# A change to a kernel

A Trainium2 kernel in Tile for eight cores. Each change is traced through the code before it is run; then its result is given, and at the end why.

## The inputs

From the reference program:

~~~python
D_MODEL = 1024
BATCH = 1
SEQ = 1024
DEPTH = 2
GRID_W = 64
CTX_LEN = 256
ATTN_HEADS = 4
ATTN_HEAD_DIM = 64
ATTN_V_DIM = 2 * ATTN_HEAD_DIM
ATTN_WIDTH = ATTN_HEADS * ATTN_V_DIM
QK_WIDTH = ATTN_HEADS * 2 * ATTN_HEAD_DIM
POOL_WINDOWS = (2, 4, 8, 16)
POOL_WIDTH = D_MODEL // 4
POOL_GROUP = POOL_WIDTH // len(POOL_WINDOWS)
CONV_WIDTH = D_MODEL // 4
CONV_KERNEL = 31
CONV_PAD = CONV_KERNEL // 2
MIX_WIDTH = ATTN_WIDTH + POOL_WIDTH + CONV_WIDTH
IN_WIDTH = 2 * QK_WIDTH + ATTN_WIDTH + POOL_WIDTH + 2 * CONV_WIDTH
SPLITS = (QK_WIDTH, 2 * QK_WIDTH, 2 * QK_WIDTH + ATTN_WIDTH,
          2 * QK_WIDTH + ATTN_WIDTH + POOL_WIDTH,
          2 * QK_WIDTH + ATTN_WIDTH + POOL_WIDTH + CONV_WIDTH)
FFN_HIDDEN = ((8 * D_MODEL + 3 * 256 - 1) // (3 * 256)) * 256
ROPE_THETA = 10000.0
EPS = 1e-6
BLOCK_Q = 128
kernel_name = "hybrid_diffattn_pool_conformer_dit"
~~~

The reference program's inputs, by name, type and shape, before any split over the cores:

~~~text
x: bfloat16 [1, 1024, 1024]
c: bfloat16 [1, 1024]
ctx: bfloat16 [1, 256, 1024]
c_ctx: bfloat16 [1024]
w_mod: bfloat16 [2, 1024, 6144]
b_mod: bfloat16 [2, 6144]
norm1_g: bfloat16 [2, 1024]
w_in: bfloat16 [2, 1024, 2304]
q_norm_g: bfloat16 [2, 64]
k_norm_g: bfloat16 [2, 64]
lambda_q1: bfloat16 [2, 64]
lambda_k1: bfloat16 [2, 64]
lambda_q2: bfloat16 [2, 64]
lambda_k2: bfloat16 [2, 64]
subln_g: bfloat16 [2, 128]
pool_w: bfloat16 [2, 4, 64, 64]
pool_scale: bfloat16 [2, 256]
conv_dw_w: bfloat16 [2, 31, 256]
conv_dw_b: bfloat16 [2, 256]
conv_ln_g: bfloat16 [2, 256]
conv_ln_b: bfloat16 [2, 256]
w_out: bfloat16 [2, 1024, 1024]
norm2_g: bfloat16 [2, 1024]
w_ffn_in: bfloat16 [2, 1024, 5632]
w_ffn_out: bfloat16 [2, 2816, 1024]
~~~

## The kernel

This version passes the check below. Parts that the changes do not touch are left out, as marked.

~~~python
import math
import numpy as np
import concourse.bass as bass
from concourse import mybir
F32 = mybir.dt.float32
F16 = mybir.dt.float16
BF = mybir.dt.bfloat16
ACT = mybir.ActivationFunctionType
OP = mybir.AluOpType
AX = mybir.AxisListType
ALL8 = ("core_a", "core_b", "hbm")
GROUPS = [list(range(8))]
NT = 160
# ... lines 14 to 20 stand in the diff
        "ctx": (None, ALL8, None),
        "w_mod": (None, None, ALL8),
        "b_mod": (None, ALL8),
    }
def _tables():
# ... lines 26 to 36 left out
    S = sin[:, pair].T * sign[:, None]
    tab = np.zeros((8, 128, 640), np.float32)
    wins = [[2, 4], [8, 16]]
    for r in range(8):
# ... lines 41 to 43 left out
        for ch in range(2):
            for hf in range(2):
                w = wins[ch][hf]
                for (off, n, L) in ((8, 128, 1024), (152, 32, 256)):
                    tt = r * n + np.arange(n)
                    lo = np.clip(tt - w // 2, 0, L)
# ... lines 50 to 53 left out
def kernel(tc, ins, outs):
    nc = tc.nc
    V, S, G, T = nc.vector, nc.scalar, nc.gpsimd, nc.tensor
# ... lines 57 to 60 left out
    with ExitStack() as es:
        K = es.enter_context(tc.sbuf_pool(name="const", bufs=1))
        W = es.enter_context(tc.sbuf_pool(name="wst", bufs=NRING))
        A = es.enter_context(tc.sbuf_pool(name="act", bufs=1))
        R2 = es.enter_context(tc.sbuf_pool(name="rot", bufs=2))
# ... lines 66 to 73 stand in the diff
                              reason="load behind the send's source")
        crow = K.tile([16, 128], BF, name="crow")
        nc.sync.dma_start(out=crow[0:8, :], in_=ins["c"][0, :].rearrange("(a b) -> a b", b=128))
        nc.sync.dma_start(out=crow[8:16, :], in_=ins["c_ctx"][:].rearrange("(a b) -> a b", b=128))
        eye32 = K.tile([128, 128], F32, name="eye32")
        nc.sync.dma_start(out=eye32[:], in_=eye_d[:, :])
        xrow = A.tile([128, 1024], BF, name="xrow", tag="xr", bufs=2)
# ... lines 81 to 84 left out
        def load_wmod(l):
            src = ins["w_mod"][l].rearrange("(c p) n -> p c n", p=128)
            wmod[l] = []
            for i in range(2):
                t = W.tile([128, 4096], BF, name="ws", tag="ws")
                v = t[:, 0:3072].rearrange("p (a b) -> p a b", b=768)
                for q in range(2):
                    nc.sync.dma_start(out=v[:, 2 * q:2 * q + 2, :], in_=src[:, 4 * i + 2 * q:4 * i + 2 * q + 2, :])
                wmod[l].append(v)
        rowE = K.tile([32, 128], BF, name="rowE")
        rowC = K.tile([124, 128], BF, name="rowC")
        rowD = K.tile([34, 128], BF, name="rowD")
        S.dma_start(out=rowE[0:12, :], in_=ins["b_mod"].rearrange("l (a b) -> (l a) b", b=128))
# ... lines 98 to 103 stand in the diff
        tab = K.tile([128, 640], F32, name="tab_sb")
        lamr = K.tile([128, 2, 4, 64], BF, name="lamr")
# ... lines 106 to 112 stand in the diff
                o += r
            for i, nm in enumerate(("lambda_q1", "lambda_k1", "lambda_q2", "lambda_k2")):
                nc.sync.dma_start(out=lamr[:, :, i, :], in_=ins[nm][:, :].unsqueeze(0).to_broadcast([128, 2, 64]))
            for l in range(2):
                for h in range(2):
                    nc.sync.dma_start(out=pw[h * 64:(h + 1) * 64, l, :, h * 64:(h + 1) * 64],
                                      in_=ins["pool_w"][l].rearrange("(c h) d e -> h d c e", h=2)[h])
        S.preload_act_table_set("natural_log_exp_and_others")
        epsc = K.tile([128, 1], F32, name="epsc")
# ... lines 122 to 124 left out
        def rsq(o, i, bias):
            S.activation(out=o, in_=i, func=ACT.Ln, bias=bias)
            S.activation(out=o, in_=o, func=ACT.Exp, scale=-0.5)
        def sigm(o, i):
            V.tensor_scalar(out=o, in0=i, scalar1=-1.0, scalar2=43.0, op0=OP.mult, op1=OP.min)
            S.activation(out=o, in_=o, func=ACT.Exp)
            S.activation(out=o, in_=o, func=ACT.Ln, bias=onec[:o.shape[0], 0:1])
            S.activation(out=o, in_=o, func=ACT.Exp, scale=-1.0)
        slabs = {}
        def slab(l, key, parts, shape, gate=None):
            t = W.tile([128, 4096], BF, name="ws", tag="ws")
            n = 1
            for d in shape:
                n *= d
            v = t[:, 0:n].rearrange("p (a b) -> p a b", b=shape[1])
            for (sl, s) in parts:
                d = nc.sync.dma_start(out=v[sl] if sl is not None else v, in_=s)
                if gate is not None:
# ... lines 143 to 151 stand in the diff
            win_slab(l, "v", 1024, 512)
            win_slab(l, "ab", 1792, 512)
            win_slab(l, "up", 1536, 256)
        def load_wout(l, gate):
            src = ins["w_out"][l].rearrange("(c p) n -> p c n", p=128)
            for j in range(2):
                slab(l, ("wo", j), [((ALLP, slice(4 * i, 4 * i + 4), ALLP), src[:, 4 * i:4 * i + 4, j * 512:(j + 1) * 512])
                                    for i in range(2)], [8, 512], gate)
        def load_ffn_in(l, js, gate):
            w = ins["w_ffn_in"][l].rearrange("(c p) n -> p c n", p=128)
            for j in js:
                slab(l, ("fi", j), [((ALLP, ALLP, slice(0, 256)), w[:, :, j * 256:(j + 1) * 256]),
                                    ((ALLP, ALLP, slice(256, 512)), w[:, :, 2816 + j * 256:2816 + (j + 1) * 256])], [8, 512], gate)
        def load_ffn_out(l):
            w = ins["w_ffn_out"][l].rearrange("(c p) n -> p c n", p=128)
            if l == 0:
                for j in range(6):
                    n = min(4, 22 - 4 * j)
                    slab(l, ("fo", j), [((ALLP, slice(2 * i, 2 * i + 2), ALLP), w[:, 4 * j + 2 * i:4 * j + 2 * i + 2, :])
                                        for i in range(n // 2)], [n, 1024])
            else:
                for mp in range(4):
                    for hf in range(2):
                        slab(l, ("fo", mp, hf), [(None, w[:, 11 * hf:11 * hf + 11, mp * 256:(mp + 1) * 256])], [11, 256])
        eyeb = K.tile([128, 128], BF, name="eyeb")
        eyeh = K.tile([128, 128], F16, name="eyeh")
        V.tensor_copy(out=eyeb[:], in_=eye32[:])
        ones = {}
        for n in (1024, 256, 128):
            ones[n] = K.tile([128, 128], BF, name=f"ones{n}")
            V.memset(ones[n][:], 1.0 / n)
        ones256h = K.tile([128, 128], F16, name="ones256h")
# ... lines 184 to 191 left out
        V.tensor_copy(out=c32[:], in_=pc[:, 0:16])
# ... lines 193 to 195 left out
        V.tensor_tensor(out=csl[:], in0=cth[:], in1=c32[:], op=OP.mult)
        cs = K.tile([128, 8, 4], F16, name="cs")
        V.tensor_copy(out=cs[:, :, 0:2], in_=csl[:].rearrange("p (d c) -> p c d", d=2))
        V.tensor_tensor(out=cs[:, :, 2:4], in0=csl[:].rearrange("p (d c) -> p c d", d=2), in1=cs[:, :, 0:2], op=OP.subtract)
        V.tensor_copy(out=eyeh[:], in_=eye32[:])
        mod = [K.tile([128, 8, 12], F32, name=f"mod{l}") for l in range(2)]
        modmine = [K.tile([128, 6, 2], F32, name=f"modmine{l}") for l in range(2)]
        def buffers(l):
# ... lines 204 to 211 left out
            d["hs"] = A.tile([128, hf], F16, name=f"hs{l}", tag="hs", bufs=1)
            d["hr"] = A.tile([128, 10, hf], F16, name=f"hr{l}", tag="hr", bufs=1)
# ... lines 214 to 216 left out
        bufs = [buffers(0)]
# ... lines 218 to 223 left out
        def send(dst, src, **kw):
            s = cc.sems[sem_i[0]]
            sem_i[0] += 1
            inc = cc.remote_dma_broadcast_einops(dst, src, remote_sem=s, **kw)
# ... lines 228 to 234 left out
        V.tensor_copy(out=parE[:], in_=ppe[:, 0:32])
        def mods_partial(l):
            pm = psg()
            for j in range(6):
                for c in range(8):
                    T.matmul(pm[:, j * 4:(j + 1) * 4], lhsT=wmod[l][c // 4][:, c % 4, j * 128:(j + 1) * 128], rhs=cs[:, c, :],
                             start=(c == 0), stop=(c == 7))
            pmv = pm[:, 0:24].rearrange("p (j q) -> p j q", q=4)
# ... lines 243 to 254 stand in the diff
        win_slab(0, "up", 1536, 256)
        load_wmod(1)
        xT = A.tile([128, 8, NT], F32, name="xT")
        for half in range(2):
            px = psS()
            pxb = px[:].bitcast(BF)
# ... lines 261 to 267 left out
        class Norm:
            def __init__(self, l, which, n, hl):
                self.l, self.which, self.n, self.hl = l, which, n, hl
                self.sq = A.tile([128, 8, NT], BF, name="xsq", tag="xsq", bufs=1)
# ... lines 272 to 277 left out
            def finish(self, gcol):
                l, which, n, hl = self.l, self.which, self.n, self.hl
                rstd = A.tile([128, NT], F32, name="rstd", tag="rstd", bufs=2)
                rsq(rstd[:, 0:n], self.pm[:, 0:n], epsc[:, 0:1])
                xn = A.tile([128, 8, NT], F32, name="xn", tag="xn", bufs=1)
                h = A.tile([128, 8, NT], F16, name="h", tag="h", bufs=1)
                lo = A.tile([128, 8, NT], F16, name="hlo", tag="hlo", bufs=1) if hl else None
                Am = A.tile([128, 8, 2], F32, name="Am", tag="Am", bufs=2)
# ... lines 286 to 318 left out
        h, hlo = norm.finish(parE[:, 12:20])
        swap = [i ^ 1 for i in range(32)]
        ropeT = []
        def rope_tables(l):
            gsw = K.tile([128, 2], F32, name=f"gsw{l}")
            gq = parE[:, 28 + l:32:2]
            V.stream_shuffle(out=gsw[:], in_=gq, mask=swap)
            rt = K.tile([128, 4, 128], F32, name=f"rope{l}")
            eng = V if l == 0 else G
            for i in (1, 0):
                eng.tensor_scalar(out=rt[:, 2 * i, :], in0=tab[:, 0:128], scalar1=parE[:, 28 + l + 2 * i:29 + l + 2 * i], scalar2=None, op0=OP.mult)
                eng.tensor_scalar(out=rt[:, 2 * i + 1, :], in0=tab[:, 128:256], scalar1=gsw[:, i:i + 1], scalar2=None, op0=OP.mult)
# ... lines 331 to 354 stand in the diff
        lams = K.tile([128, 4], F32, name="lams")
        V.tensor_reduce(out=lams[:], in_=lamp[:], axis=AX.X, op=OP.add)
        lame = K.tile([128, 4], F32, name="lame")
        S.activation(out=lame[:], in_=lams[:], func=ACT.Exp)
        lamc = []
# ... lines 360 to 377 left out
        def qk(l, key, isk, h, lo, n, ps, write):
            w = slabs[(l, key)]
            parts = [h] if lo is None else [h, lo]
            for b in range(2):
                for hh in range(2):
# ... lines 383 to 385 left out
                    for c in range(8):
                        for src in parts:
                            T.matmul(ps[:, b * 512 + hh * NT:b * 512 + hh * NT + n], lhsT=w[:, c, m * 128:(m + 1) * 128],
                                     rhs=src[:, c, 0:n], start=(i == 0), stop=(i == nmm - 1))
                            i += 1
                pv = ps[:, b * 512:b * 512 + 2 * NT].rearrange("p (h t) -> p h t", t=NT)
                sq = R2.tile([128, 2, NT], F16, name="qsq")
                S.activation(out=sq[:, :, 0:n], in_=pv[:, :, 0:n], func=ACT.Square, scale=1.0 / 16)
# ... lines 394 to 411 stand in the diff
            nhl = 2 if full else 1
            streams = [(15, 128, 8, 128), (173, 32, 152, 32)][:2 if full else 1]
            conds = [(0, 0, NX), (1, NX, NT)] if full else [(0, 0, NX)]
            B = bufs[l]
            ks5 = B["ks"][:].rearrange("p (h u) (l t) -> p h u l t", u=2, l=nhl)
# ... lines 417 to 440 stand in the diff
                    t1v = t1[:, hh, :].rearrange("p (u t) -> p u t", u=2)
                    rx = rstd[:, hh, 0:NX].rearrange("p (u t) -> p u t", u=2)
# ... lines 443 to 450 stand in the diff
                        for (d0, d1, s0, s1) in ((0, 64, 0, NX), (64, 80, NX, NT)):
                            yv = y[:, hh, s0:s1].rearrange("p (u t) -> p u t", u=2)
                            S.copy(out=qs5[:, hd, :, 0, d0:d1], in_=yv)
                            last_q[0] = V.tensor_tensor(out=qs5[:, hd, :, 1, d0:d1], in0=yv, in1=qs5[:, hd, :, 0, d0:d1], op=OP.subtract)
            sA, sB = psS(), psS()
            qk(l, "k", 1, h, hlo, NT, sA, wr_k)
            send(B["kr"][:], B["ks"][:], **A2A)
# ... lines 458 to 461 left out
            pv = sA[:, 1024:1536]
# ... lines 463 to 465 left out
            S.copy(out=vs5[:, :, 0, 0:128], in_=pvh)
            V.tensor_copy(out=vs5[:, :, 1, 0:128], in_=pvh)
            pvc = psg()
            for m in range(4):
                for c in range(8):
                    T.matmul(pvc[:, m * 32:(m + 1) * 32], lhsT=wv[:, c, m * 128:(m + 1) * 128], rhs=h[:, c, NX:NT],
                             start=(c == 0), stop=(c == 7))
# ... lines 473 to 481 stand in the diff
            pa, pb = sB[:, 1024:1536], psg()
            for (ps, off) in ((pb, 256), (pa, 0)):
                for m in range(2):
                    for c in range(8):
                        T.matmul(ps[:, m * NT:m * NT + n], lhsT=wab[:, c, off + m * 128:off + (m + 1) * 128], rhs=h[:, c, 0:n],
                                 start=(c == 0), stop=(c == 7))
            pav = pa[:, 0:2 * NT].rearrange("p (m t) -> p m t", t=NT)
# ... lines 489 to 497 stand in the diff
                for c in range(8):
                    T.matmul(pu[:, m * NT:m * NT + n], lhsT=wup[:, c, m * 128:(m + 1) * 128], rhs=h[:, c, 0:n],
                             start=(c == 0), stop=(c == 7))
            puv = pu[:, 0:2 * NT].rearrange("p (m t) -> p m t", t=NT)
            S.copy(out=P[:, :, 8:136], in_=puv[:, :, 0:NX])
            if full:
                S.copy(out=P[:, :, 152:184], in_=puv[:, :, NX:NT])
            nst = len(streams)
            def cvw(ap, s):
                return ap[:, s * 60:(s + 1) * 60].rearrange("p (c t) -> p c t", t=30)
            def plw(ap, s):
                return ap[:, nst * 60 + s * 32:nst * 60 + (s + 1) * 32].rearrange("p (c t) -> p c t", t=16)
            for s, (eo, en, po, pn) in enumerate(streams):
                ch, phv = cvw(B["hs"], s), plw(B["hs"], s)
                G.tensor_copy(out=ch[:, :, 0:15], in_=E[:, :, eo:eo + 15])
                G.tensor_copy(out=ch[:, :, 15:30], in_=E[:, :, eo + en - 15:eo + en])
# ... lines 514 to 520 stand in the diff
            prods = [(0, 0), (1, 0), (0, 1)] if full else [(0, 0)]
            qx = A.tile([128, 5, 2, 128], F16, name="qx", tag="qx", bufs=1)
            for b in range(4):
                qv = qr[:, 2 * b:2 * b + 2, :].rearrange("p s (l t) -> p l s t", l=nhl)
                for li in range(nhl):
                    V.tensor_copy(out=qx[:, b, li, :].rearrange("p (s t) -> p s t", s=2), in_=qv[:, li, :, 0:64])
            if full:
                qv = qr[:].rearrange("p s (l t) -> p l s t", l=nhl)
                for li in range(nhl):
                    G.tensor_copy(out=qx[:, 4, li, :].rearrange("p (s t) -> p s t", s=8), in_=qv[:, li, :, 64:80])
            vctx = A.tile([128, 2, 128], F16, name="vctx", tag="vctx", bufs=1)
# ... lines 532 to 564 stand in the diff
                for b in range(c0 // 128, c1 // 128):
                    i1 = rstd[:, b * 128 - c0:(b + 1) * 128 - c0]
                    i0 = o32[:, b * 128:(b + 1) * 128]
                    if b < 4:
                        dst, ns = B["os"][:, 2 * b:2 * b + 2, 0:64], 2
                    else:
# ... lines 571 to 591 stand in the diff
                                rhs = kv[c * 64:(c + 1) * 64, 4 * blk_i:4 * blk_i + 4, ki, 0:NX]
                                o = so[c][:, blk_i * 512:(blk_i + 1) * 512].rearrange("p (r t) -> p r t", t=128)
                            else:
# ... lines 595 to 607 stand in the diff
                        T.matmul(pa_[:, k * 128:(k + 1) * 128], lhsT=p1[:, kt * 128:(kt + 1) * 128], rhs=d1[:], start=False, stop=True)
# ... lines 609 to 615 stand in the diff
                    else:
# ... lines 617 to 693 stand in the diff
                V.tensor_copy(out=mix[:, 0:4, 0:NX].rearrange("p h (u t) -> p h u t", u=2), in_=orv[:, :, :, 0:64])
                V.tensor_copy(out=mix[:, 0:4, NX:NT].rearrange("p h (u t) -> p h u t", u=2), in_=orv[:, :, :, 64:80])
            def mixc(c):
                if c < 4 and not full:
                    return B["or"][:, 2 * c:2 * c + 2, :].rearrange("p u t -> p (u t)")
                return mix[:, c, 0:n]
# ... lines 700 to 717 left out
            for ms in BANKS:
                for m in ms:
                    for c in (0, 1, 2, 3):
                        mm = T.matmul(accm(m), lhsT=slabs[(l, ("wo", m // 4))][:, c, (m % 4) * 128:(m % 4 + 1) * 128], rhs=mixc(c),
# ... lines 722 to 725 left out
            if l == 0:
                bufs.append(buffers(1))
                b1 = bufs[1]
                cc = cc_es.enter_context(tc.collective(
                    replica_groups=GROUPS, sems=5,
                    shared_outs=[b1["kr"][:], b1["qr"][:], b1["vr"][:], b1["or"][:], b1["hr"][:, 1:9, :]]))
            else:
                fin = A.tile([128, 8, 128], BF, name="fin", tag="xr", bufs=2)
                orow = A.tile([128, 1024], BF, name="orow", tag="xr", bufs=2)
# ... lines 735 to 741 stand in the diff
                    pg, pu_ = psg(), psg()
                else:
                    s_ = psS()
                    pg, pu_ = s_[:, 0:512], s_[:, 512:1024]
# ... lines 746 to 752 left out
                tg = R2.tile([128, 2, NT], F32, name="tg", tag="tg")
                last_tanh = S.activation(out=tg[:, :, 0:n], in_=gv, func=ACT.Tanh, scale=0.5)
                V.scalar_tensor_tensor(out=tg[:, :, 0:n], in0=tg[:, :, 0:n], scalar=1.0, in1=gv, op0=OP.add, op1=OP.mult)
                V.tensor_tensor(out=f[:, 2 * j:2 * j + 2, 0:n], in0=tg[:, :, 0:n], in1=uv, op=OP.mult)
# ... lines 757 to 763 stand in the diff
                load_in(1)
                acc = psS()
                for c in range(16):
                    for m in range(8):
                        T.matmul(accm(m), lhsT=slabs[(l, ("fo", c // 4))][:, c % 4, m * 128:(m + 1) * 128], rhs=f[:, c, 0:n],
                                 start=(c == 0 and m % 3 == 0), stop=False)
                norm = Norm(1, 0, NT, False)
                for ms in BANKS:
                    for m in ms:
                        for c in range(16, 22):
                            mm = T.matmul(accm(m), lhsT=slabs[(l, ("fo", c // 4))][:, c % 4, m * 128:(m + 1) * 128], rhs=f[:, c, 0:n],
                                          start=False, stop=(c == 21 and m == ms[-1]))
                    residual(g2h, ms, mm, norm)
                h, hlo = norm.finish(parE[:, 20:28])
# ... lines 778 to 794 left out
~~~

## The check

Each version is built for the chip and then run in the instruction-level simulator with its race detector on. The run must end, and the outputs must be finite and agree with the reference within bounds. A version can fail by a data race, a semaphore race, a deadlock, NaN or inf, wrong values, a read of memory that it has not written, or a refusal by the build. The simulator fills memory that was never written with NaN and refuses most reads of bytes that still belong to an earlier tile. Tile gives a tile its slot at its first write; tiles of one tag take their slots in the order in which the code first writes them, while other ready work may be reordered; a deadlock over slots is found when the kernel is built.

## Change 1, to the kernel above

~~~diff
--- before.py
+++ after.py
@@ -14,7 +14,7 @@
 NX = 128
 NC_ = 32
 EPS = 1e-6
-NRING = 8
+NRING = 11
 def input_shard_spec():
     return {
         "x": (None, ALL8, None),
@@ -66,8 +66,12 @@
         PS = es.enter_context(tc.psum_pool(name="ps", bufs=2))
         def psS():
             return PS.tile([128, 1536], F32, name="S", tag="S", bufs=2)
-        def psg(dt=F32):
-            return PS.tile([128, 512 if dt == F32 else 1024], dt, name="g", tag="g", bufs=2)
+        flip = [0]
+        def psg(dt=F32, tag=None):
+            if tag is None:
+                tag = "gx"[flip[0] % 2]
+                flip[0] += 1
+            return PS.tile([128, 512 if dt == F32 else 1024], dt, name=tag, tag=tag, bufs=1)
         def after(ins, on):
             tc.add_manual_dep(ins.ins, on.ins.name,
                               mybir.DependencyInfo(mybir.DependencyClass.Sync, mybir.DependencyReason.DATA),
@@ -98,6 +102,7 @@
         S.dma_start(out=rowE[12:28, :], in_=ins["norm1_g"].rearrange("l (a b) -> (l a) b", b=128))
         S.dma_start(out=rowE[28:30, :].rearrange("p (u d) -> p u d", u=2), in_=ins["q_norm_g"][:, :].unsqueeze(1).to_broadcast([2, 2, 64]))
         S.dma_start(out=rowE[30:32, :].rearrange("p (u d) -> p u d", u=2), in_=ins["k_norm_g"][:, :].unsqueeze(1).to_broadcast([2, 2, 64]))
+        S.dma_start(out=rowC[:], in_=ins["conv_dw_w"].rearrange("l k (a b) -> (l k a) b", b=128))
         load_wmod(0)
         pid_s = nc.sync.partition_id()
         pid_v = nc.vector.partition_id()
@@ -106,7 +111,6 @@
         pw = K.tile([128, 2, 2, 128], BF, name="pw")
         V.memset(pw[:], 0.0)
         def small_loads():
-            nc.sync.dma_start(out=rowC[:], in_=ins["conv_dw_w"].rearrange("l k (a b) -> (l k a) b", b=128))
             o = 0
             for nm, r in (("norm2_g", 16), ("pool_scale", 4), ("conv_dw_b", 4), ("conv_ln_g", 4), ("conv_ln_b", 4), ("subln_g", 2)):
                 nc.sync.dma_start(out=rowD[o:o + r, :], in_=ins[nm].rearrange("l (a b) -> (l a) b", b=128))
@@ -143,9 +147,9 @@
                     after(d, gate)
             slabs[(l, key)] = v
         ALLP = slice(None)
-        def win_slab(l, key, n0, n):
+        def win_slab(l, key, n0, n, gate=None):
             src = ins["w_in"][l].rearrange("(c p) n -> p c n", p=128)
-            slab(l, key, [((ALLP, slice(4 * i, 4 * i + 4), ALLP), src[:, 4 * i:4 * i + 4, n0:n0 + n]) for i in range(2)], [8, n])
+            slab(l, key, [((ALLP, slice(4 * i, 4 * i + 4), ALLP), src[:, 4 * i:4 * i + 4, n0:n0 + n]) for i in range(2)], [8, n], gate)
         def load_in(l):
             win_slab(l, "k", 512, 512)
             win_slab(l, "q", 0, 512)
@@ -243,12 +247,31 @@
             mm = modmine[l]
             lo = K.tile([128, 6, 2], F32, name=f"modlo{l}")
             V.tensor_tensor(out=lo[:], in0=pmv[:, :, 2:4], in1=parE[:, 6 * l:6 * l + 6].unsqueeze(2).to_broadcast([128, 6, 2]), op=OP.add)
-            V.tensor_tensor(out=mm[:], in0=pmv[:, :, 0:2], in1=lo[:], op=OP.add)
+            last = V.tensor_tensor(out=mm[:], in0=pmv[:, :, 0:2], in1=lo[:], op=OP.add)
+            mm_ins = last
             send(mod[l][:], mm[:].rearrange("p a b -> p (a b)"), **REP)
-        mods_partial(0)
+            return mm_ins
         win_slab(0, "k", 512, 512)
         nc.sync.dma_start(out=tab[:], in_=tab_d[bass.ds(pid_s, 1), :, :].rearrange("o p f -> (o p) f"))
-        win_slab(0, "q", 0, 512)
+        parC = K.tile([128, 124], F32, name="parC")
+        ppc = psg(BF)
+        T.transpose(ppc[:, 0:124], rowC[:], eyeb[0:124, 0:124])
+        V.tensor_copy(out=parC[:], in_=ppc[:, 0:124])
+        diag = [None, None]
+        def build_diag(l, eng, a, b, step):
+            if diag[l] is None:
+                diag[l] = A.tile([128, 62, 128], BF, name="diag", tag="big", bufs=1)
+            for j in range(a, b, step):
+                n = min(step, b - j)
+                eng.tensor_tensor(out=diag[l][:, j:j + n, :], in0=eyeb[:].unsqueeze(1).to_broadcast([128, n, 128]),
+                                  in1=parC[:, 62 * l + j:62 * l + j + n].unsqueeze(2).to_broadcast([128, n, 128]), op=OP.mult)
+        build_diag(0, V, 0, 28, 4)
+        mm0 = mods_partial(0)
+        wps = psg()
+        for i in range(9):
+            w_ = T.matmul(wps[:], lhsT=eyeb[:], rhs=xrow[:, 0:512], start=True, stop=True)
+            after(w_, mm0)
+        win_slab(0, "q", 0, 512, mm0)
         small_loads()
         win_slab(0, "v", 1024, 512)
         win_slab(0, "ab", 1792, 512)
@@ -331,24 +354,11 @@
             ropeT.append(rt)
         rope_tables(0)
         invc = tab[:, 256:640].rearrange("p (c t) -> p c t", t=192)
-        parC = K.tile([128, 124], F32, name="parC")
-        ppc = psg(BF)
-        T.transpose(ppc[:, 0:124], rowC[:], eyeb[0:124, 0:124])
-        V.tensor_copy(out=parC[:], in_=ppc[:, 0:124])
         parD = K.tile([128, 34], F32, name="parD")
         ppd = psg(BF)
         T.transpose(ppd[:, 0:34], rowD[:], eyeb[0:34, 0:34])
         V.tensor_copy(out=parD[:], in_=ppd[:, 0:34])
-        diag = [None, None]
-        def build_diag(l):
-            dg = A.tile([128, 62, 128], BF, name="diag", tag="big", bufs=1)
-            step, eng = (4, V) if l == 0 else (2, G)
-            for j in range(0, 62, step):
-                n = min(step, 62 - j)
-                eng.tensor_tensor(out=dg[:, j:j + n, :], in0=eyeb[:].unsqueeze(1).to_broadcast([128, n, 128]),
-                                  in1=parC[:, 62 * l + j:62 * l + j + n].unsqueeze(2).to_broadcast([128, n, 128]), op=OP.mult)
-            diag[l] = dg
-        build_diag(0)
+        build_diag(0, G, 28, 62, 2)
         lamp = K.tile([128, 4, 64], F32, name="lamp")
         V.tensor_tensor(out=lamp[:], in0=lamr[:].rearrange("p l (a b) d -> p (l a) b d", b=2)[:, :, 0, :],
                         in1=lamr[:].rearrange("p l (a b) d -> p (l a) b d", b=2)[:, :, 1, :], op=OP.mult)
@@ -394,18 +404,21 @@
                 pm = psg()
                 pmv = pm[:, 0:2 * NT].rearrange("p (h t) -> p h t", t=NT)
                 T.matmul(pmv[:, :, 0:n], lhsT=blk[:], rhs=sq[:, :, 0:n], start=True, stop=True)
-                rstd = R2.tile([128, 2, NT], F32, name="qrstd")
+                tp1 = R2.tile([128, 640], F32, name="tp1", tag="p", bufs=4)
+                tp2 = R2.tile([128, 640], F32, name="tp2", tag="p", bufs=4)
+                rstd = tp1[:, 0:320].rearrange("p (h t) -> p h t", h=2)
+                y = tp1[:, 320:640].rearrange("p (h t) -> p h t", h=2)
                 rsq(rstd[:, :, 0:n], pmv[:, :, 0:n], epsc[:, 0:1])
                 rt = ropeT[l]
                 Ct = rt[:, 2 * isk, :].unsqueeze(1).to_broadcast([128, 2, NX])
                 St = rt[:, 2 * isk + 1, :].unsqueeze(1).to_broadcast([128, 2, NX])
-                sw = R2.tile([128, 2, NX], F32, name="qsw")
-                V.stream_shuffle(out=sw[:], in_=pv[:, :, 0:NX], mask=swap)
-                t1 = R2.tile([128, 2, NX], F32, name="qt1")
-                V.tensor_tensor(out=t1[:], in0=pv[:, :, 0:NX], in1=Ct, op=OP.mult)
-                G.tensor_tensor(out=sw[:], in0=sw[:], in1=St, op=OP.mult)
-                V.tensor_tensor(out=t1[:], in0=t1[:], in1=sw[:], op=OP.add)
-                write(b, t1, pv, rstd)
+                sw = tp2[:, 0:256].rearrange("p (h t) -> p h t", h=2)
+                V.stream_shuffle(out=sw, in_=pv[:, :, 0:NX], mask=swap)
+                t1 = tp2[:, 256:512].rearrange("p (h t) -> p h t", h=2)
+                V.tensor_tensor(out=t1, in0=pv[:, :, 0:NX], in1=Ct, op=OP.mult)
+                G.tensor_tensor(out=sw, in0=sw, in1=St, op=OP.mult)
+                V.tensor_tensor(out=t1, in0=t1, in1=sw, op=OP.add)
+                write(b, t1, pv, rstd, y)
         for l in range(2):
             full = l == 0
             n = NT if full else NX
@@ -417,24 +430,23 @@
             qs5 = B["qs"][:].rearrange("p (h u) (l t) -> p h u l t", u=2, l=nhl)
             kg = parE[:, 30 + l:31 + l]
             qg = parE[:, 28 + l:29 + l]
-            def wr_k(b, t1, pv, rstd):
+            def wr_k(b, t1, pv, rstd, y):
                 hs = slice(2 * b, 2 * b + 2)
                 if full:
-                    y = R2.tile([128, 2, NT], F32, name="qy")
                     yx, yc = y[:, :, 0:NX], y[:, :, NX:NT]
                 else:
                     yx, yc = ks5[:, hs, 0, 0, 0:NX], ks5[:, hs, 0, 0, NX:NT]
-                V.tensor_tensor(out=yx, in0=t1[:], in1=rstd[:, :, 0:NX], op=OP.mult)
+                V.tensor_tensor(out=yx, in0=t1, in1=rstd[:, :, 0:NX], op=OP.mult)
                 V.scalar_tensor_tensor(out=yc, in0=pv[:, :, NX:NT], scalar=kg, in1=rstd[:, :, NX:NT], op0=OP.mult, op1=OP.mult)
                 if full:
-                    S.copy(out=ks5[:, hs, 0, 0, :], in_=y[:])
-                    V.tensor_tensor(out=ks5[:, hs, 0, 1, :], in0=y[:], in1=ks5[:, hs, 0, 0, :], op=OP.subtract)
+                    S.copy(out=ks5[:, hs, 0, 0, :], in_=y)
+                    V.tensor_tensor(out=ks5[:, hs, 0, 1, :], in0=y, in1=ks5[:, hs, 0, 0, :], op=OP.subtract)
                     G.tensor_copy(out=ks5[:, hs, 1, 0, :], in_=ks5[:, hs, 0, 0, :])
                     S.copy(out=ks5[:, hs, 1, 1, :], in_=ks5[:, hs, 0, 1, :])
                 else:
                     S.copy(out=ks5[:, hs, 1, 0, :], in_=ks5[:, hs, 0, 0, :])
             last_q = [None]
-            def wr_q(b, t1, pv, rstd):
+            def wr_q(b, t1, pv, rstd, y):
                 for hh in range(2):
                     hd = 2 * b + hh
                     hx = qs5[:, hd, :, 0, 0:64]
@@ -443,8 +455,7 @@
                     if not full:
                         last_q[0] = V.tensor_tensor(out=hx, in0=t1v, in1=rx, op=OP.mult)
                 if full:
-                    y = R2.tile([128, 2, NT], F32, name="qy")
-                    V.tensor_tensor(out=y[:, :, 0:NX], in0=t1[:], in1=rstd[:, :, 0:NX], op=OP.mult)
+                    V.tensor_tensor(out=y[:, :, 0:NX], in0=t1, in1=rstd[:, :, 0:NX], op=OP.mult)
                     V.scalar_tensor_tensor(out=y[:, :, NX:NT], in0=pv[:, :, NX:NT], scalar=qg, in1=rstd[:, :, NX:NT], op0=OP.mult, op1=OP.mult)
                     for hh in range(2):
                         hd = 2 * b + hh
@@ -473,9 +484,8 @@
             last_v = V.tensor_copy(out=vs5[:, :, :, 128:160],
                                    in_=pvc[:, 0:128].rearrange("p (h t) -> p h t", h=4).unsqueeze(2).to_broadcast([128, 4, 2, 32]))
             send(B["vr"][:], B["vs"][:], **A2A)
-            load_wout(l, last_v)
-            load_ffn_in(l, range(11), last_v)
-            load_ffn_out(l)
+            load_wout(l, None)
+            load_ffn_in(l, range(2), None)
             E = A.tile([128, 2, 220], F16, name="E", tag="E", bufs=1)
             P = A.tile([128, 2, 192], F16, name="P", tag="P", bufs=1)
             wab = slabs[(l, "ab")]
@@ -489,9 +499,9 @@
             pbv = pb[:, 0:2 * NT].rearrange("p (m t) -> p m t", t=NT)
             th = R2.tile([128, 2, NT], F32, name="th", tag="tg")
             sigm(th[:, :, 0:n], pbv[:, :, 0:n])
-            V.tensor_tensor(out=E[:, :, 15:143], in0=th[:, :, 0:NX], in1=pav[:, :, 0:NX], op=OP.mult)
+            last_e = V.tensor_tensor(out=E[:, :, 15:143], in0=th[:, :, 0:NX], in1=pav[:, :, 0:NX], op=OP.mult)
             if full:
-                V.tensor_tensor(out=E[:, :, 173:205], in0=th[:, :, NX:NT], in1=pav[:, :, NX:NT], op=OP.mult)
+                last_e = V.tensor_tensor(out=E[:, :, 173:205], in0=th[:, :, NX:NT], in1=pav[:, :, NX:NT], op=OP.mult)
             wup = slabs[(l, "up")]
             pu = psg()
             for m in range(2):
@@ -514,7 +524,11 @@
                 G.tensor_copy(out=phv[:, :, 0:8], in_=P[:, :, po:po + 8])
                 G.tensor_copy(out=phv[:, :, 8:16], in_=P[:, :, po + pn - 8:po + pn])
             send(B["hr"][:, 1:9, :], B["hs"][:], **REP)
-            mix = A.tile([128, 8, NT], F16, name="mix", tag="mix", bufs=1)
+            load_ffn_in(l, range(2, 11), last_e)
+            load_ffn_out(l)
+            if l == 0:
+                mods_partial(1)
+            mix = A.tile([128, 8, NT], F16, name="mix", tag="hlo", bufs=1)
             kr, qr, vr = B["kr"], B["qr"], B["vr"]
             kv = kr[:].rearrange("p r (l t) -> p r l t", l=nhl)
             rs, nl, ep, sg = lamc[l]
@@ -532,33 +546,43 @@
             vtc = A.tile([128, 8, 32], F16, name="vtc", tag="vtc", bufs=1)
             def ctx_v():
                 G.tensor_copy(out=vtc[:], in_=vr[:, :, 128:160])
-                pt = psg(F16)
+                pt = psg(F16, tag="x")
                 for j in range(2):
                     T.transpose(pt[:, j * 128:(j + 1) * 128], vtc[:, 4 * j:4 * j + 4, :].rearrange("p r t -> p (r t)"), eyeh[:])
                 V.tensor_copy(out=vctx[:].rearrange("p a b -> p (a b)"), in_=pt[:, 0:256])
-            def softmax(sc_ap, width):
-                mx = R2.tile([128, 1], F32, name="mx", bufs=4)
-                V.tensor_reduce(out=mx[:], in_=sc_ap, axis=AX.X, op=OP.max)
-                nb = R2.tile([128, 1], F32, name="nb", bufs=4)
-                V.tensor_scalar(out=nb[:], in0=mx[:], scalar1=-0.125, scalar2=None, op0=OP.mult)
-                p = R2.tile([128, 1280], F16, name="p", bufs=4)
-                z = R2.tile([128, 1], F32, name="z", bufs=4)
-                S.activation(out=p[:, 0:width], in_=sc_ap, func=ACT.Exp, bias=nb[:, 0:1], scale=0.125, accum_out=z[:, 0:1])
-                r = R2.tile([128, 1], F32, name="r", bufs=4)
-                V.reciprocal(out=r[:], in_=z[:])
-                return p, r
+            def softmax2(so, width):
+                mxs = R2.tile([128, 2, 4], F32, name="mxs", bufs=2)
+                nch = (width + 511) // 512
+                for i in range(nch):
+                    for c in range(2):
+                        V.tensor_reduce(out=mxs[:, c, i:i + 1], in_=so[c][:, i * 512:min(width, (i + 1) * 512)], axis=AX.X, op=OP.max)
+                res = []
+                for c in range(2):
+                    nb = R2.tile([128, 1], F32, name="nb", bufs=4)
+                    if nch > 1:
+                        V.tensor_reduce(out=nb[:], in_=mxs[:, c, 0:nch], axis=AX.X, op=OP.max)
+                        V.tensor_scalar(out=nb[:], in0=nb[:], scalar1=-0.125, scalar2=None, op0=OP.mult)
+                    else:
+                        V.tensor_scalar(out=nb[:], in0=mxs[:, c, 0:1], scalar1=-0.125, scalar2=None, op0=OP.mult)
+                    p = R2.tile([128, 1280], F16, name="p", tag="p", bufs=4)
+                    z = R2.tile([128, 1], F32, name="z", bufs=4)
+                    S.activation(out=p[:, 0:width], in_=so[c][:, 0:width], func=ACT.Exp, bias=nb[:, 0:1], scale=0.125, accum_out=z[:, 0:1])
+                    r = R2.tile([128, 1], F32, name="r", bufs=4)
+                    V.reciprocal(out=r[:], in_=z[:])
+                    res.append((p, r))
+                return res
             def diags(r0, r1):
                 d0 = R2.tile([128, 128], F16, name="d0")
                 d1 = R2.tile([128, 128], F16, name="d1")
                 V.tensor_scalar(out=d0[:], in0=eyeh[:], scalar1=r0[:, 0:1], scalar2=rs[:, 0:1], op0=OP.mult, op1=OP.mult)
                 V.tensor_scalar(out=d1[:], in0=eyeh[:], scalar1=r1[:, 0:1], scalar2=nl[:, 0:1], op0=OP.mult, op1=OP.mult)
                 return d0, d1
-            o32 = A.tile([128, 640], F32, name="o32", tag="o32", bufs=1)
+            o32 = A.tile([128, 640], F32, name="o32", tag="xsq", bufs=1)
             def subln(c0, c1):
                 w_ = c1 - c0
                 sq = R2.tile([128, 384], BF, name="osq", bufs=1)
                 S.activation(out=sq[:, 0:w_], in_=o32[:, c0:c1], func=ACT.Square)
-                pm = psg()
+                pm = psg(tag="x")
                 T.matmul(pm[:, 0:w_], lhsT=ones[128][:], rhs=sq[:, 0:w_], start=True, stop=True)
                 rstd = R2.tile([128, 384], F32, name="orstd", bufs=1)
                 rsq(rstd[:, 0:w_], pm[:, 0:w_], ep[:, 0:1])
@@ -571,21 +595,19 @@
                         dst, ns = B["os"][:, :, 64:80], 8
                     V.scalar_tensor_tensor(out=dst, in0=i0.rearrange("p (s t) -> p s t", s=ns), scalar=sg[:, 0:1],
                                            in1=i1.rearrange("p (s t) -> p s t", s=ns), op0=OP.mult, op1=OP.mult)
-            for b in range(5 if full else 4):
+            def scores(b):
                 isx = b < 4
                 if isx:
                     sps = [psS(), psS()]
                     so = [sps[0][:, :], sps[1][:, :]]
-                    nkt, width = 10, 1280
+                    width, regs = 1280, (0, 1, 2)
                 else:
                     sc_ = psS()
                     so = [sc_[:, 0:512], sc_[:, 512:1024]]
-                    nkt, width = 2, 256
-                for (qi, ki) in prods:
-                    st, sp = (qi, ki) == prods[0], (qi, ki) == prods[-1]
-                    for blk_i in range(3):
-                        if not isx and blk_i < 2:
-                            continue
+                    width, regs = 256, (2,)
+                for blk_i in regs:
+                    for (qi, ki) in prods:
+                        st, sp = (qi, ki) == prods[0], (qi, ki) == prods[-1]
                         for c in range(2):
                             lhs = qx[c * 64:(c + 1) * 64, b, qi, :]
                             if blk_i < 2:
@@ -595,13 +617,88 @@
                                 rhs = kv[c * 64:(c + 1) * 64, :, ki, NX:NT]
                                 o = so[c][:, width - 256:width].rearrange("p (r t) -> p r t", t=32)
                             T.matmul(o, lhsT=lhs, rhs=rhs, start=st, stop=sp)
-                p0, r0 = softmax(so[0][:, 0:width], width)
-                p1, r1 = softmax(so[1][:, 0:width], width)
+                return so, width
+            nblk = 5 if full else 4
+            def halo_and_conv():
+                for s, (eo, en, po, pn) in enumerate(streams):
+                    lft = B["hr"][:, bass.ds(pid_v, 1), :].rearrange("p o f -> p (o f)")
+                    rgt = B["hr"][:, bass.ds(pid_v + 2, 1), :].rearrange("p o f -> p (o f)")
+                    V.tensor_copy(out=E[:, :, eo - 15:eo], in_=cvw(lft, s)[:, :, 15:30])
+                    V.tensor_copy(out=E[:, :, eo + en:eo + en + 15], in_=cvw(rgt, s)[:, :, 0:15])
+                    V.tensor_copy(out=P[:, :, po - 8:po], in_=plw(lft, s)[:, :, 8:16])
+                    V.tensor_copy(out=P[:, :, po + pn:po + pn + 8], in_=plw(rgt, s)[:, :, 0:8])
+                B5 = A.tile([128, 2, 5, 62], F16, name="B5", tag="B5", bufs=1)
+                for j in range(4):
+                    G.tensor_copy(out=B5[:, :, j, :], in_=E[:, :, 32 * j:32 * j + 62])
+                if full:
+                    G.tensor_copy(out=B5[:, :, 4, :], in_=E[:, :, 158:220])
+                nb5 = 5 if full else 4
+                py = psg(tag="x")
+                for ch in range(2):
+                    for tap in range(31):
+                        T.matmul(py[:, ch * NT:ch * NT + n].rearrange("p (j t) -> p j t", t=32), lhsT=diag[l][:, tap * 2 + ch, :],
+                                 rhs=B5[:, ch, 0:nb5, tap:tap + 32], start=(tap == 0), stop=(tap == 30))
+                y16 = A.tile([128, 2, NT], F16, name="y16")
+                for ch in range(2):
+                    S.activation(out=y16[:, ch, 0:n], in_=py[:, ch * NT:ch * NT + n], func=ACT.Identity,
+                                 bias=parD[:, 20 + 2 * l + ch:21 + 2 * l + ch])
+                pmn = psg(tag="x")
+                for ch in range(2):
+                    T.matmul(pmn[:, 0:n], lhsT=ones256h[:], rhs=y16[:, ch, 0:n], start=(ch == 0), stop=(ch == 1))
+                dd = A.tile([128, 2, NT], F32, name="dd")
+                V.tensor_tensor(out=dd[:, :, 0:n], in0=y16[:, :, 0:n], in1=pmn[:, 0:n].unsqueeze(1).to_broadcast([128, 2, n]), op=OP.subtract)
+                dsq = A.tile([128, 2, NT], BF, name="dsq")
+                S.activation(out=dsq[:, :, 0:n], in_=dd[:, :, 0:n], func=ACT.Square)
+                pvr = psg(tag="x")
+                for ch in range(2):
+                    T.matmul(pvr[:, 0:n], lhsT=ones[256][:], rhs=dsq[:, ch, 0:n], start=(ch == 0), stop=(ch == 1))
+                vr_ = A.tile([128, NT], F32, name="cvr")
+                rsq(vr_[:, 0:n], pvr[:, 0:n], epsc[:, 0:1])
+                V.tensor_tensor(out=dd[:, :, 0:n], in0=dd[:, :, 0:n], in1=vr_[:, 0:n].unsqueeze(1).to_broadcast([128, 2, n]), op=OP.mult)
+                zt = A.tile([128, 2, NT], F32, name="zt")
+                for ch in range(2):
+                    V.tensor_scalar(out=dd[:, ch, 0:n], in0=dd[:, ch, 0:n], scalar1=parD[:, 24 + 2 * l + ch:25 + 2 * l + ch],
+                                    scalar2=parD[:, 28 + 2 * l + ch:29 + 2 * l + ch], op0=OP.mult, op1=OP.add)
+                sigm(zt[:, :, 0:n], dd[:, :, 0:n])
+                V.tensor_tensor(out=mix[:, 6:8, 0:n], in0=zt[:, :, 0:n], in1=dd[:, :, 0:n], op=OP.mult)
+            def pool_mix():
+                m_ = 192 if full else 144
+                s2 = A.tile([128, 2, 192], F32, name="s2")
+                s4 = A.tile([128, 2, 192], F32, name="s4", tag="h", bufs=1)
+                s8 = A.tile([128, 192], F32, name="s8")
+                s16 = A.tile([128, 192], F32, name="s16")
+                G.tensor_tensor(out=s2[:, :, 1:m_], in0=P[:, :, 0:m_ - 1], in1=P[:, :, 1:m_], op=OP.add)
+                G.tensor_tensor(out=s4[:, :, 2:m_ - 1], in0=s2[:, :, 1:m_ - 2], in1=s2[:, :, 3:m_], op=OP.add)
+                G.tensor_tensor(out=s8[:, 4:m_ - 3], in0=s4[:, 1, 2:m_ - 5], in1=s4[:, 1, 6:m_ - 1], op=OP.add)
+                G.tensor_tensor(out=s16[64:128, 8:m_ - 7], in0=s8[64:128, 4:m_ - 11], in1=s8[64:128, 12:m_ - 3], op=OP.add)
+                Wm = A.tile([128, 2, 192], F32, name="Wm", tag="xn", bufs=1)
+                G.tensor_tensor(out=Wm[0:64, 0, 8:m_ - 8], in0=s2[0:64, 0, 8:m_ - 8], in1=invc[0:64, 0, 8:m_ - 8], op=OP.mult)
+                G.tensor_tensor(out=Wm[64:128, 0, 8:m_ - 8], in0=s4[64:128, 0, 8:m_ - 8], in1=invc[64:128, 0, 8:m_ - 8], op=OP.mult)
+                G.tensor_tensor(out=Wm[0:64, 1, 8:m_ - 8], in0=s8[0:64, 8:m_ - 8], in1=invc[0:64, 1, 8:m_ - 8], op=OP.mult)
+                G.tensor_tensor(out=Wm[64:128, 1, 8:m_ - 8], in0=s16[64:128, 8:m_ - 8], in1=invc[64:128, 1, 8:m_ - 8], op=OP.mult)
+                pmx = A.tile([128, 2, NT], F16, name="pmx")
+                G.tensor_tensor(out=pmx[:, :, 0:NX], in0=Wm[:, :, 8:136], in1=P[:, :, 8:136], op=OP.subtract)
+                if full:
+                    G.tensor_tensor(out=pmx[:, :, NX:NT], in0=Wm[:, :, 152:184], in1=P[:, :, 152:184], op=OP.subtract)
+                pp = psg(tag="x")
+                for ch in range(2):
+                    T.matmul(pp[:, ch * NT:ch * NT + n], lhsT=pw[:, l, ch, :], rhs=pmx[:, ch, 0:n], start=True, stop=True)
+                for ch in range(2):
+                    V.tensor_scalar(out=mix[:, 4 + ch, 0:n], in0=pp[:, ch * NT:ch * NT + n],
+                                    scalar1=parD[:, 16 + 2 * l + ch:17 + 2 * l + ch], scalar2=None, op0=OP.mult)
+            cur = scores(0)
+            for b in range(nblk):
+                isx = b < 4
+                so, width = cur
+                nkt = 10 if isx else 2
+                (p0, r0), (p1, r1) = softmax2(so, width)
+                if b + 1 < nblk:
+                    cur = scores(b + 1)
                 d0, d1 = diags(r0, r1)
                 aT = R2.tile([128, 10, 128], F16, name="aT")
                 for g0 in range(0, nkt, 4):
                     k_n = min(4, nkt - g0)
-                    pa_ = psg()
+                    pa_ = psg(tag="g")
                     for k in range(k_n):
                         kt = g0 + k
                         T.matmul(pa_[:, k * 128:(k + 1) * 128], lhsT=p0[:, kt * 128:(kt + 1) * 128], rhs=d0[:], start=True, stop=False)
@@ -609,7 +706,7 @@
                     S.copy(out=aT[:, g0:g0 + k_n, :], in_=pa_[:, 0:k_n * 128].rearrange("p (k t) -> p k t", t=128))
                 if b == 0:
                     ctx_v()
-                po_ = psg()
+                po_ = psg(tag="x")
                 for kt in range(nkt):
                     if isx:
                         vt = vr[:, kt, 0:128] if kt < 8 else vctx[:, kt - 8, :]
@@ -617,77 +714,15 @@
                         vt = vctx[:, kt, :]
                     T.matmul(po_[:, 0:128], lhsT=vt, rhs=aT[:, kt, :], start=(kt == 0), stop=(kt == nkt - 1))
                 V.tensor_copy(out=o32[:, b * 128:(b + 1) * 128], in_=po_[:, 0:128])
+                if b == 0:
+                    halo_and_conv()
+                if b == 1:
+                    pool_mix()
                 if b == 2:
                     subln(0, 384)
             subln(384, 640 if full else 512)
             send(B["or"][:], B["os"][:], **A2A)
-            for s, (eo, en, po, pn) in enumerate(streams):
-                lft = B["hr"][:, bass.ds(pid_v, 1), :].rearrange("p o f -> p (o f)")
-                rgt = B["hr"][:, bass.ds(pid_v + 2, 1), :].rearrange("p o f -> p (o f)")
-                V.tensor_copy(out=E[:, :, eo - 15:eo], in_=cvw(lft, s)[:, :, 15:30])
-                V.tensor_copy(out=E[:, :, eo + en:eo + en + 15], in_=cvw(rgt, s)[:, :, 0:15])
-                V.tensor_copy(out=P[:, :, po - 8:po], in_=plw(lft, s)[:, :, 8:16])
-                V.tensor_copy(out=P[:, :, po + pn:po + pn + 8], in_=plw(rgt, s)[:, :, 0:8])
-            B5 = A.tile([128, 2, 5, 62], F16, name="B5", tag="B5", bufs=1)
-            for j in range(4):
-                G.tensor_copy(out=B5[:, :, j, :], in_=E[:, :, 32 * j:32 * j + 62])
-            if full:
-                G.tensor_copy(out=B5[:, :, 4, :], in_=E[:, :, 158:220])
-            nb5 = 5 if full else 4
-            py = psg()
-            for ch in range(2):
-                for tap in range(31):
-                    T.matmul(py[:, ch * NT:ch * NT + n].rearrange("p (j t) -> p j t", t=32), lhsT=diag[l][:, tap * 2 + ch, :],
-                             rhs=B5[:, ch, 0:nb5, tap:tap + 32], start=(tap == 0), stop=(tap == 30))
-            y16 = A.tile([128, 2, NT], F16, name="y16")
-            for ch in range(2):
-                S.activation(out=y16[:, ch, 0:n], in_=py[:, ch * NT:ch * NT + n], func=ACT.Identity,
-                             bias=parD[:, 20 + 2 * l + ch:21 + 2 * l + ch])
-            pmn = psg()
-            for ch in range(2):
-                T.matmul(pmn[:, 0:n], lhsT=ones256h[:], rhs=y16[:, ch, 0:n], start=(ch == 0), stop=(ch == 1))
-            dd = A.tile([128, 2, NT], F32, name="dd")
-            V.tensor_tensor(out=dd[:, :, 0:n], in0=y16[:, :, 0:n], in1=pmn[:, 0:n].unsqueeze(1).to_broadcast([128, 2, n]), op=OP.subtract)
-            dsq = A.tile([128, 2, NT], BF, name="dsq")
-            S.activation(out=dsq[:, :, 0:n], in_=dd[:, :, 0:n], func=ACT.Square)
-            pvr = psg()
-            for ch in range(2):
-                T.matmul(pvr[:, 0:n], lhsT=ones[256][:], rhs=dsq[:, ch, 0:n], start=(ch == 0), stop=(ch == 1))
-            vr_ = A.tile([128, NT], F32, name="vr")
-            rsq(vr_[:, 0:n], pvr[:, 0:n], epsc[:, 0:1])
-            V.tensor_tensor(out=dd[:, :, 0:n], in0=dd[:, :, 0:n], in1=vr_[:, 0:n].unsqueeze(1).to_broadcast([128, 2, n]), op=OP.mult)
-            zt = A.tile([128, 2, NT], F32, name="zt")
-            for ch in range(2):
-                V.tensor_scalar(out=dd[:, ch, 0:n], in0=dd[:, ch, 0:n], scalar1=parD[:, 24 + 2 * l + ch:25 + 2 * l + ch],
-                                scalar2=parD[:, 28 + 2 * l + ch:29 + 2 * l + ch], op0=OP.mult, op1=OP.add)
-            sigm(zt[:, :, 0:n], dd[:, :, 0:n])
-            V.tensor_tensor(out=mix[:, 6:8, 0:n], in0=zt[:, :, 0:n], in1=dd[:, :, 0:n], op=OP.mult)
-            m_ = 192 if full else 144
-            s2 = A.tile([128, 2, 192], F32, name="s2")
-            s4 = A.tile([128, 2, 192], F32, name="s4")
-            s8 = A.tile([128, 192], F32, name="s8")
-            s16 = A.tile([128, 192], F32, name="s16")
-            G.tensor_tensor(out=s2[:, :, 1:m_], in0=P[:, :, 0:m_ - 1], in1=P[:, :, 1:m_], op=OP.add)
-            G.tensor_tensor(out=s4[:, :, 2:m_ - 1], in0=s2[:, :, 1:m_ - 2], in1=s2[:, :, 3:m_], op=OP.add)
-            G.tensor_tensor(out=s8[:, 4:m_ - 3], in0=s4[:, 1, 2:m_ - 5], in1=s4[:, 1, 6:m_ - 1], op=OP.add)
-            G.tensor_tensor(out=s16[64:128, 8:m_ - 7], in0=s8[64:128, 4:m_ - 11], in1=s8[64:128, 12:m_ - 3], op=OP.add)
-            Wm = A.tile([128, 2, 192], F32, name="Wm")
-            G.tensor_tensor(out=Wm[0:64, 0, 8:m_ - 8], in0=s2[0:64, 0, 8:m_ - 8], in1=invc[0:64, 0, 8:m_ - 8], op=OP.mult)
-            G.tensor_tensor(out=Wm[64:128, 0, 8:m_ - 8], in0=s4[64:128, 0, 8:m_ - 8], in1=invc[64:128, 0, 8:m_ - 8], op=OP.mult)
-            G.tensor_tensor(out=Wm[0:64, 1, 8:m_ - 8], in0=s8[0:64, 8:m_ - 8], in1=invc[0:64, 1, 8:m_ - 8], op=OP.mult)
-            G.tensor_tensor(out=Wm[64:128, 1, 8:m_ - 8], in0=s16[64:128, 8:m_ - 8], in1=invc[64:128, 1, 8:m_ - 8], op=OP.mult)
-            pmx = A.tile([128, 2, NT], F16, name="pmx")
-            G.tensor_tensor(out=pmx[:, :, 0:NX], in0=Wm[:, :, 8:136], in1=P[:, :, 8:136], op=OP.subtract)
-            if full:
-                G.tensor_tensor(out=pmx[:, :, NX:NT], in0=Wm[:, :, 152:184], in1=P[:, :, 152:184], op=OP.subtract)
-            pp = psg()
-            for ch in range(2):
-                T.matmul(pp[:, ch * NT:ch * NT + n], lhsT=pw[:, l, ch, :], rhs=pmx[:, ch, 0:n], start=True, stop=True)
-            for ch in range(2):
-                V.tensor_scalar(out=mix[:, 4 + ch, 0:n], in0=pp[:, ch * NT:ch * NT + n],
-                                scalar1=parD[:, 16 + 2 * l + ch:17 + 2 * l + ch], scalar2=None, op0=OP.mult)
             if l == 0:
-                mods_partial(1)
                 rope_tables(1)
             orv = B["or"][:].rearrange("p (h u) t -> p h u t", u=2)
             if full:
@@ -735,7 +770,7 @@
                 every = A.tile([128, 8, 1024], BF, name="every", tag="big", bufs=1)
                 cc = cc_es.enter_context(tc.collective(replica_groups=GROUPS, shared_outs=[every[:]], sems=4))
             h2, _ = norm2.finish(parD[:, 8 * l:8 * l + 8])
-            f = A.tile([128, 22, NT], BF, name="f", tag="f", bufs=1)
+            f = A.tile([128, 22, NT], BF, name="f", tag="ks", bufs=1)
             for j in range(11):
                 wf = slabs[(l, ("fi", j))]
                 if j % 3 == 2:
@@ -757,7 +792,7 @@
             if l == 0:
                 with tc.issue_after(last_tanh.ins):
                     S.preload_act_table_set("natural_log_exp_and_others")
-                build_diag(1)
+                build_diag(1, G, 0, 62, 2)
             g2h = A.tile([128, 8, 2], F32, name="g2h", tag="g2h", bufs=2)
             V.tensor_scalar(out=g2h[:], in0=modv(l, 5), scalar1=0.5, scalar2=None, op0=OP.mult)
             if l == 0:
~~~

### Trace

1. The diff in order.
 - `NRING` 8→11: tag "ws", 8192 B a slot.
 - `psg`: one tag with two slots becomes tags "g" and "x" with one each.
 - rowC load moves to the scalar queue, out of `small_loads`.
 - `win_slab` takes a gate.
 - `mods_partial` returns its last add.
 - parC and part of diag 0 are built before `mods_partial(0)`; nine warm-up matmuls into `wps`; slab q gated on `mm0`.
 - The rest of diag 0 moves to GpSimd.
 - `qk` scratch packs into two tiles of tag "p"; `wr_k` and `wr_q` get `y`.
 - wout and fi gates change; `mods_partial(1)` moves up.
 - mix→"hlo", o32→"xsq", s4→"h", Wm→"xn", f→"ks"; "vr" scratch becomes "cvr".
 - `softmax2` takes chunked maxima; scores run one block ahead; conv and pool move inside the attention loop.

2. PSUM space. S takes 2 × 3 banks, g and x one each: 8 banks as before. An F16 or BF tile of 1024 columns is 2048 B, one bank.

3. Can two live `psg` tiles claim one slot? `pg, pu_ = psg(), psg()` are consecutive calls, so one takes g and the other x. In `qk`, `pm` is read by `rsq` before the next call's first write. `pvc`, `pb` and `pu` are each read right after their matmuls. In the loop `pa_` is always g; `pt`, `po_`, `py`, `pmn`, `pvr`, `pp` and `subln`'s `pm` are x. At b=0, `pt` is copied to `vctx` before `po_` is written, and `po_` is copied to o32 before `py`. Where `Norm` allocates its `pm` is not printed; between `Norm(1, 0, NT, False)` and its `finish` the printed lines use only `psS`, so no cycle shows there.

4. Scores ahead by one. `cur = scores(0)` fills both S slots with two tiles. At b=0 `softmax2` reads them (three maxima each and the Exp) before `scores(1)` writes the next pair. Between b=3 and b=4 one S tile follows two. sA and sB have had their readers: `pvh`, and `pav` in the E products. The order of first writes therefore never needs a slot whose reader comes later in the code. That is no deadlock.

5. Softmax numbers. Width 1280: nch=3, chunks 0:512, 512:1024, 1024:1280. Block 2 writes `width - 256`, that is 1024:1280, so every read column is written. Slots 0..2 of `mxs` are written and `0:nch` is read. For b=4 width is 256, nch=1, and only `mxs[:, c, 0:1]` is read. Negated maximum times 0.125 is the old bias. Loops are now region first, products inside: each region sees start on (0,0) and stop on the last product, and nothing else in its bank opens in between. The two c values are different row tiles but write different banks (for b=4, columns 0:512 and 512:1024).

6. The tag "p" packing. 640 × 4 = 2560 B = 1280 × 2 B, so no slot grows. In tp1, `rstd` is 0:320 and `y` 320:640, each 2 × 160; in tp2, `sw` is 0:256 and `t1` 256:512, each 2 × 128. No overlap. `qk` makes 2 tiles per b, 4 per call; k uses all four slots, q takes them again after k's writes, then p0 and p1 follow. Layer 1's q has n=128 and reads `rstd[:, hh, 0:NX]` only. The GpSimd multiply has both inputs in SBUF.

7. Borrowed slots.
 - hlo: last read in the k and q matmuls; mix's first write is in conv at b=0, later. Layer 1's norm passes False, so only mix follows.
 - xsq: o32 is 2560 B, sq 8 × 160 × 2 = 2560 B; o32 starts after norm 1, and norm 2's squares come after `subln`.
 - h: s4 is 1536 B; the up matmuls are h's last reads; h2 comes after pool.
 - xn: Wm, likewise between two `finish` calls.
 - ks: first writes in code order are ks0, f0, ks1, f1; `buffers(1)` creates ks1 before f0, but a slot is taken at the first write. Lines 214 to 216, the rest of `buffers`, are not printed.
 - vr: the conv scratch now runs while the received vr is still read in blocks 1 to 4; its own name "cvr" prevents a slot wait there.

8. SBUF. The ring adds 3 × 8192 = 24576 B. Removed: qrstd, qy 2 × 1280 each and qsw, qt1 2 × 1024 each = 9216; mix and o32 5120; s4 and Wm 3072; f 7040; total 24448. A ks slot of 8 × 320 × 2 = 5120 B would grow to 7040, adding 1920. Net is about 2 KiB; the complete total cannot be formed from the printed lines.

9. Ring order. First 11 tiles: wmod0 (2), k, q, v, ab, up, wmod1 (2), wo (2). fi0 and fi1 take wmod0's slots; fi2 to fi6 the five w_in slots; fi7 and fi8 wait for wmod1. Could they block `mods_partial(1)`, which stands after them in the code? Its matmuls need only wmod1's loads, done far earlier, and `cs`; neither needs a later load. fi9 and fi10 wait for wo, read after attention. The fo slabs wait for fi reads. No edge points back.

10. Gates. `mm0` needs wmod0, rowE and c, all loaded before the q slab. `last_e` needs the ab slab, ungated. Both return objects used with `.ins`, as `last_v` was. `mm_ins` is returned after the send, so `mm0` is set.

11. Early diag. rowC is loaded on the scalar queue before its transpose; eyeb is copied earlier. VectorE writes 0..27 in 7 steps of 4, GpSimd 28..61 in 17 of 2: all 62. `if diag[l] is None` keeps one tile. `every` takes "big" only after diag 1. The warm-up reads xrow (bf16, 512 columns, one bank); its load lies in unprinted lines and `wps` is never read.

12. Sends. `mod[1]` now goes before `or`; `sem_i` counts in trace order, identical on all cores, same number of sends. The halo reads of `B["hr"]` stall VectorE until peers send; each peer sends hr before its attention and that send needs nothing received, so no cross-core cycle. Conv reads E margins 0:15, 143:158, 158:173, 205:220, all written first.

13. Weighing. No fault is found in the printed lines. The riskiest new access is f in ks's slot, closed by the first-write order ks0, f0, ks1, f1 and the tracked read of ks by `send(B["kr"][:], B["ks"][:], **A2A)`. What remains open is the SBUF total, and unseen `psg` users around the norm. The forecast is that it passes.

Verdict before the run: it passes the check (chance of passing: 77 in 100).

### Result

The version passed the check.

## Why change 1 passed

A near version deadlocked:

~~~text
concourse.bass_interp.DeadlockException: Deadlock detected!
Tile ws_807 (needed by I-808, InstDMACopy from kernel.py::145) is waiting for a slot of tag 'ws' (without tag= or offset=, a tile's tag is its name) of pool 'wst' (bufs=11); all of that tag's slots are held by ws_703, ws_706, ws_709, ws_712, ws_786, ws_789, ws_792, ws_795, ws_798, ws_801, ws_804.
Tile vr_1100 (needed by I-1101, InstActivation from kernel.py::130) is waiting for a slot of tag 'vr' (without tag= or offset=, a tile's tag is its name) of pool 'act' (bufs=1); all of that tag's slots are held by vr0_184.
[cut]
~~~

From that version to this one:

~~~diff
--- before.py
+++ after.py
@@ -653,5 +653,5 @@
                 for ch in range(2):
                     T.matmul(pvr[:, 0:n], lhsT=ones[256][:], rhs=dsq[:, ch, 0:n], start=(ch == 0), stop=(ch == 1))
-                vr_ = A.tile([128, NT], F32, name="vr")
+                vr_ = A.tile([128, NT], F32, name="cvr")
                 rsq(vr_[:, 0:n], pvr[:, 0:n], epsc[:, 0:1])
                 V.tensor_tensor(out=dd[:, :, 0:n], in0=dd[:, :, 0:n], in1=vr_[:, 0:n].unsqueeze(1).to_broadcast([128, 2, n]), op=OP.mult)
~~~

The riskiest change moves the conv into attention block 0. There `vr_ = A.tile([128, NT], F32, name="cvr")` takes a tag of its own.

The near version named this tile "vr". The message shows `vr_1100` waiting for the single slot of tag 'vr', held by `vr0_184`: likely the received V, since `kr, qr, vr = B["kr"], B["qr"], B["vr"]`. Block 0 has read it before the conv, but blocks 1 to 3 still read it through `vt = vr[:, kt, 0:128] if kt < 8`.

The cycle is likely this. The waiting activation is the first in `rsq` and must read `pvr`, which holds the only slot of tag "x". Block 1's `po_ = psg(tag="x")` needs that slot, and its matmuls must read V before `vr0_184` is released. `ws_807` is likely downstream: a later slab waiting for slots that work after attention frees.

The deciding rule, from the message and Tile's allocation: a tile without `tag=` or `offset=` uses its name as tag, and with `bufs=1` waits for the holder's last use, here its last read. The kernel before the change also said "vr", but its conv stood after the attention loop, when V's reads were done.

On a chip. No chip run of this version is shown, and a pass in the simulator leaves that open.

The trace in hindsight. The forecast was right. Step 7 decided it by naming "cvr", though it spoke of "a slot wait"; the near run shows a deadlock. Step 7's "still read in blocks 1 to 4" is false: block 4 takes `vctx[:, kt, :]`, so the reads are in blocks 1 to 3. Step 8's "Net is about 2 KiB" omits cvr: 24576 + 1920 − 24448 = 2048, plus 160 × 4 = 640, gives 2688 B before small statistics tiles and padding. Step 12's "that send needs nothing received" is false: layer 1's `hs` comes from an `h` that follows layer 0's output projection, which reads the received `B["or"]` through `mix`. Those receipts come from earlier sends, so its conclusion of no cross-core cycle stands. Step 13 ranked f in ks's slot as riskiest; the near run points to the conv scratch. The pass settles the SBUF total and the slot orders around the norm for the build. The `buffers` lines behind steps 7 and 8 are left out.

To carry over. When a block moves ahead of later reads of a long-lived tile, compare the default tags of its scratch tiles with that tile's tag, and trace whether those reads need a slot the block itself holds.
